# A change to a kernel

A Trainium2 kernel in raw Bass. Each change is traced through the code before it is run; then its result is given, and at the end why.

## The inputs

From the reference program:

~~~python
D_MODEL = 1024
BATCH = 1
SEQ = 1024
DEPTH = 1
N_MEM = 256
ATTN_HEADS = 8
ATTN_KV_HEADS = 2
ATTN_HEAD_DIM = 64
ATTN_WIDTH = ATTN_HEADS * ATTN_HEAD_DIM
ATTN_KV_WIDTH = ATTN_KV_HEADS * ATTN_HEAD_DIM
WINDOW = 128
BLOCK = 128
RET_HEADS = 4
RET_HEAD_DIM = 128
RET_WIDTH = RET_HEADS * RET_HEAD_DIM
RET_CHUNK = 128
MIX_WIDTH = ATTN_WIDTH + RET_WIDTH
IN_COLS = ATTN_WIDTH + 2 * ATTN_KV_WIDTH + 4 * RET_WIDTH
XA_HEADS = 4
XA_HEAD_DIM = D_MODEL // XA_HEADS
D_FF = -(-(8 * D_MODEL) // (3 * 256)) * 256
ROPE_THETA = 10000.0
EPS = 1e-6
kernel_name = "hybrid_swa_retention_memxattn_block"
_drawn_inputs = setup_inputs
def setup_inputs(seed: int = 0) -> dict:
    key = jax.random.key(seed)
    ks = jax.random.split(key, 24)
    f32 = jnp.float32
    def w(k, shape, fan_in):
        return jax.random.normal(k, shape, f32) * (fan_in ** -0.5)
    def gain(k, n):
        return 1.0 + 0.05 * jax.random.normal(k, (DEPTH, n), f32)
    base = 1.0 - jnp.exp2(-5.0 - jnp.arange(RET_HEADS, dtype=f32))
    base_logit = jnp.log(base / (1.0 - base))
    return {
        "x": jax.random.normal(ks[0], (BATCH, SEQ, D_MODEL), f32),
        "mem": jax.random.normal(ks[1], (BATCH, N_MEM, D_MODEL), f32),
        "norm_mix_pre": gain(ks[2], D_MODEL),
        "norm_mix_post": gain(ks[3], D_MODEL),
        "w_in": w(ks[4], (DEPTH, D_MODEL, IN_COLS), D_MODEL),
        "attn_sink": 0.5 * jax.random.normal(ks[5], (DEPTH, ATTN_HEADS), f32),
        "attn_out_norm": gain(ks[6], ATTN_WIDTH),
        "ret_decay_fwd": base_logit[None] + 0.1 * jax.random.normal(ks[7], (DEPTH, RET_HEADS), f32),
        "ret_decay_bwd": base_logit[None] + 0.1 * jax.random.normal(ks[8], (DEPTH, RET_HEADS), f32),
        "ret_gn": gain(ks[9], RET_WIDTH),
        "w_out": w(ks[10], (DEPTH, MIX_WIDTH, D_MODEL), MIX_WIDTH),
        "norm_xa_pre": gain(ks[11], D_MODEL),
        "norm_xa_post": gain(ks[12], D_MODEL),
        "norm_mem": gain(ks[13], D_MODEL),
        "xa_wq": w(ks[14], (DEPTH, D_MODEL, D_MODEL), D_MODEL),
        "xa_wkv": w(ks[15], (DEPTH, D_MODEL, 2 * D_MODEL), D_MODEL),
        "xa_wo": w(ks[16], (DEPTH, D_MODEL, D_MODEL), D_MODEL),
        "norm_ffn_pre": gain(ks[17], D_MODEL),
        "norm_ffn_post": gain(ks[18], D_MODEL),
        "ffn_w_gu": w(ks[19], (DEPTH, D_MODEL, 2 * D_FF), D_MODEL),
        "ffn_w_down": w(ks[20], (DEPTH, D_FF, D_MODEL), D_FF),
    }
def setup_inputs(seed=0):
    import zlib
    import numpy as np
    out = dict(_drawn_inputs(seed))
    spreads = {}
    factors = {'attn_sink': 8.0, 'ret_gn': 2.868}
    for name, (base, spread) in spreads.items():
        noise = np.random.default_rng([zlib.crc32(name.encode()), seed]).standard_normal(out[name].shape)
        drawn = base * np.exp(spread * noise) if base else spread * noise
        out[name] = __import__('jax').numpy.asarray(drawn.astype(out[name].dtype))
    for name, factor in factors.items():
        out[name] = (out[name] * factor).astype(out[name].dtype)
    return out
~~~

## The kernel

This version passes the check below. Parts that the changes do not touch are left out, as marked.

~~~python
from contextlib import ExitStack
import concourse.bass as bass
from concourse import mybir
import numpy as np
F32 = mybir.dt.float32
F32R = mybir.dt.float32r
ALU = mybir.AluOpType
ACT = mybir.ActivationFunctionType
AX = mybir.AxisListType
P = 128
D = 1024
S = 1024
NT = S // P
NK = D // P
N_MEM = 256
NM = N_MEM // P
AH, AKV, AD = 8, 2, 64
G = AH // AKV
RH, RD = 4, 128
# ... lines 20 to 23 left out
C_Q, C_K, C_V = 0, AH * AD, AH * AD + AKV * AD
C_RQ = C_V + AKV * AD
C_RK, C_RV, C_RG = C_RQ + RH * RD, C_RQ + 2 * RH * RD, C_RQ + 3 * RH * RD
IN_COLS = C_RG + RH * RD
ZP = 8
ZW = IN_COLS // ZP
# ... lines 30 to 32 left out
RING = 4
FG = 256
NG = DFF // FG
U_Z = 0
U_O = U_Z + ZP * NK
U_KV = U_O + 2 * NK
U_Q = U_KV + 4 * NK
U_XO = U_Q + 2 * NK
U_F = U_XO + 2 * NK
U_END = U_F + NG * (NK + 4)
TURNED = dict(x=0, qk=16, c=42, mem=58, h2=62, k=78, h3=82)
ACT_EV = dict(x=0, z=16, qk=80, c=93, o=109, mem=125, h2=129, kv=145, k=153, q=157, xo=173, h3=189, end=205)
DVE_EV = dict(x=0, qk=16, c=29, mem=45, h2=49, h3=65, end=81)
TILES = dict(z=0, o=56, kv=70, q=74, xo=88, f=102)
ROPE_A = 9 * NT
ROPE_R = ROPE_A + 5 * NT
# ... lines 49 to 81 left out
def build(nc, x, mem, norm_mix_pre, norm_mix_post, w_in, attn_sink, attn_out_norm, ret_decay_fwd,
# ... lines 83 to 85 left out
    with ExitStack() as ctx:
        def sb(name, shape, dt=F32):
            return ctx.enter_context(nc.sbuf_tensor(name, shape, dt))
        def sem(name):
            return ctx.enter_context(nc.semaphore(name))
# ... lines 91 to 98 left out
        ident = sb("ident", [P, P])
# ... lines 100 to 107 left out
        gain_a = sb("gain_a", [P, D])
        gain_b = sb("gain_b", [P, D])
# ... lines 110 to 122 left out
        rstd = sb("rstd", [P, 64])
# ... lines 124 to 133 left out
        H = overlay(
# ... lines 135 to 139 left out
        t_hi, t_lo, qT, kT, rqT, rkT, sm = (H[n] for n in ("t_hi", "t_lo", "qT", "kT", "rqT", "rkT", "sm"))
# ... lines 141 to 162 left out
        z, ropet, rope_a, rope_b, junk_c, qtab, pTw, powers = (
# ... lines 164 to 168 left out
        na, nr = NT * AD // 2, NT * RD // 2
# ... lines 170 to 175 left out
        w_loaded = [sem(f"w_loaded{i}") for i in range(RING)]
        w_rounded = sem("w_rounded")
        mem_rounded = sem("mem_rounded")
        w_split = sem("w_split")
        w_used = sem("w_used")
        tile_done = sem("tile_done")
        turned = sem("turned")
# ... lines 183 to 188 stand in the diff
        ga_in = sem("ga_in")
        gb_in = sem("gb_in")
        mem_in = sem("mem_in")
        pow_in = sem("pow_in")
        x1_in = [sem(f"x1_in{t}") for t in range(NT)]
        set_up = sem("set_up")
# ... lines 195 to 197 left out
        scaled = sem("scaled")
        added = sem("added")
        roped = sem("roped")
        gate_on = sem("gate_on")
        gated = sem("gated")
# ... lines 203 to 208 left out
        w_tr = sem("w_tr")
        w_pa = sem("w_pa")
# ... lines 211 to 213 left out
        w_a = sem("w_a")
# ... lines 215 to 219 left out
        r_scan = sem("r_scan")
        r_y = sem("r_y")
        r_yc = sem("r_yc")
        r_bn = sem("r_bn")
# ... lines 224 to 229 stand in the diff
        x_nrm = sem("x_nrm")
        x_tr = sem("x_tr")
        x_pa = sem("x_pa")
        x_pd = sem("x_pd")
# ... lines 234 to 249 left out
        x_v = x[0].rearrange("(t p) d -> t p d", p=P)
        out_v = out[0].rearrange("(t p) d -> t p d", p=P)
        def rows(v, lo=0, hi=None):
            return v[0:1, :].partition_broadcast(P) if hi is None else v[0:1, lo:hi].partition_broadcast(P)
        def bank(b, n=512):
            return ps[:, b, 0:n]
        def qk_dst(i):
            g, c = i // 2, slice(i % 2 * 512, (i % 2 + 1) * 512)
            if g < G:
                return qT[:, g, c]
            if g == G:
                return kT[:, c]
            g -= G + 1
            return rqT[:, g, c] if g < RH else rkT[:, g - RH, c]
        block = ctx.enter_context(nc.Block())
        @block.sync
        def _(sp):
            def load(u, k, dst, src, first=False):
                if not first:
                    sp.wait_ge(w_split, u + (k - RING + 1))
                sp.dma_start(dst, src).then_inc(w_loaded[k % RING], 16)
# ... lines 271 to 276 stand in the diff
            with sp.Fori(0, 2) as c:
                piece(c * NK + U_O, wout_v, bass.ts(c, 512), 512)
            with sp.Fori(0, 4) as c:
                piece(c * NK + U_KV, wkv_v, bass.ts(c, 512), 512)
            with sp.Fori(0, 2) as c:
                piece(c * NK + U_Q, wq_v, bass.ts(c, 512), 512)
            with sp.Fori(0, 2) as c:
                piece(c * NK + U_XO, wo_v, bass.ts(c, 512), 512)
            def gate_up(u, g):
                for k in range(NK):
                    load(u, k, raw[:, k % RING, :].rearrange("p (two f) -> p two f", two=2),
# ... lines 288 to 300 left out
            for t in range(NT):
                sp.wait_ge(added, 2 * NT + t + 1)
                sp.dma_start(out_v[t], x1[:, t, :]).then_inc(stored, 16)
            sp.wait_ge(stored, 16 * NT)
        @block.gpsimd
        def _(pool):
            def split(u, u0, k, width, first=False, loads=None, hi=w_hi, lo=w_lo, used=None):
                s = k % RING
                w_used_up = u + (k - RING + 1) if used is None else used
                n = 16 * ((u0 + k) // RING + 1)
                pool.wait_ge(w_loaded[s], n if loads is None else loads * 16 + n)
                if not first:
                    pool.wait_ge(w_used, w_used_up)
                nc.gpsimd.tensor_tensor(hi[:, s, 0:width], raw[:, s, 0:width],
                                        zero[:, 0:1].broadcast_to([P, width]), ALU.add).then_inc(w_rounded, 1)
                pool.wait_ge(w_rounded, u + (k + 1 - (4 * NK if u0 >= U_Q else 0)))
                nc.gpsimd.tensor_tensor(lo[:, s, 0:width], raw[:, s, 0:width], hi[:, s, 0:width].bitcast(F32),
                                        ALU.subtract).then_inc(w_split, 1)
            pool.wait_ge(set_up, 1)
            for k in range(NK):
                split(U_Z, U_Z, k, ZW, k < RING)
            with pool.Fori(1, ZP) as c:
                for k in range(NK):
                    split(c * NK + U_Z, U_Z, k, ZW, loads=c * 2)
            pool.wait_ge(gb_in, 32)
            for t in range(NT):
                pool.wait_ge(gate_on, t + 1)
                g = z[:, t, C_RG:C_RG + RH * RD]
                nc.gpsimd.tensor_tensor(g, g, gain_b[:, 512:1024], ALU.mult).then_inc(gated, 1)
            pool.wait_ge(dk_v, 12)
            pool.wait_ge(sc_ready, NT * AH)
            for h in range(RH):
                if h:
                    pool.wait_ge(r_y, NT * h)
                for f in range(2):
# ... lines 336 to 343 stand in the diff
                    split(u0 + NK, u0 + NK, k, 512, hi=w_hi2, lo=w_lo2, used=u0 + RING)
                for k in range(RING, NK):
                    split(u0 + NK, u0 + NK, k, 512, used=u0 + k + 1)
# ... lines 347 to 352 left out
            output_units(U_O)
            add_rows(0)
            with pool.Fori(0, 4) as c:
# ... lines 356 to 365 left out
            for k in range(NK):
                split(U_F, U_F, k, 512)
                if k == RING - 1:
                    pool.wait_ge(turned, TURNED["h3"] + 2 * NT)
# ... lines 370 to 378 left out
        def _(pe):
# ... lines 380 to 402 left out
            def last_piece(u, seen, hi2, lo2):
                for t in range(NT):
                    pe.wait_ge(act_ev, seen + t + 1)
                    for k in range(NK):
                        if t == 0:
                            pe.wait_ge(w_split, u + k + 1)
                        hi, lo = (hi2, lo2) if k < RING else (w_hi, w_lo)
                        last = three(ps[:, t, :], t_hi[:, k, t * P:(t + 1) * P], t_lo[:, k, t * P:(t + 1) * P],
                                     hi[:, k % RING, :], lo[:, k % RING, :], k == 0, k == NK - 1)
# ... lines 412 to 415 left out
            def turn_rows(t, srcs, b, ready, free):
                ready()
                for half in range(2):
                    free(half)
# ... lines 420 to 426 stand in the diff
                          lambda half: pe.wait_ge(dve_ev, 2 * (t - 4) + half + 1) if t >= 4 else None)
            pe.wait_ge(dve_ev, DVE_EV["qk"])
            with pe.Fori(0, ZP) as c:
                product(c * NK + U_Z, NT, ZW,
                        lambda t: pe.wait_ge(act_ev, c * NT + (ACT_EV["z"] - NT + t + 1)),
                        rows_by_weights(t_hi, t_lo, ZW))
# ... lines 433 to 435 left out
            groups += [(lambda t, o=C_RQ + h * RD: z[:, t, o:o + RD], ROPE_R) for h in range(2 * RH)]
            pe.wait_ge(act_ev, ACT_EV["qk"])
            for i in range(2 * len(groups)):
                src, steps = groups[i // 2]
                pe.wait_ge(roped, steps)
                if i >= 8:
                    if i % 2 == 0:
                        pe.wait_ge(act_ev, ACT_EV["qk"] + (i - 8) // 2 + 1)
                    else:
                        pe.wait_ge(dve_ev, DVE_EV["qk"] + (i - 8) // 2 + 1)
                for j in range(4):
                    last = transpose_to(i % 8, j * P, src(4 * (i % 2) + j))
                last.then_inc(turned, 1)
            pe.wait_ge(act_ev, ACT_EV["c"])
            pe.wait_ge(dve_ev, DVE_EV["c"])
# ... lines 451 to 516 left out
            def outputs(h):
                pe.wait_ge(r_qd, 2 * h + 2)
                pe.wait_ge(r_scan, 14 * (h + 1))
                for n in range(NT):
                    if n % 4 == 0:
# ... lines 522 to 524 left out
                        elif n == 0:
                            pe.wait_ge(w_a, NT)
                    o = ps[:, 6 + n // 4, (n % 4) * P:(n % 4 + 1) * P]
                    terms = [(smt[:, n, :], z[:, n, C_RV + h * RD:C_RV + (h + 1) * RD])]
# ... lines 529 to 535 left out
            chunk_products(0)
            for h in range(RH):
                if h + 1 < RH:
                    chunk_products(h + 1)
# ... lines 540 to 546 stand in the diff
            product(U_O, NT, 512, lambda t: pe.wait_ge(act_ev, ACT_EV["o"] - NT + t + 1),
                    rows_by_weights(t_hi, t_lo, 512))
            last_piece(U_O + NK, ACT_EV["o"], w_hi2, w_lo2)
            def turn_tile(stage, n0, t):
                turn_rows(t, lambda j: y[:, t, j * P:(j + 1) * P], 4 + 2 * (t % 2),
                          lambda: pe.wait_ge(scaled, n0 + t + 1),
                          lambda half: pe.wait_ge(dve_ev, DVE_EV[stage] + 2 * (t - 2) + half + 1) if t >= 2 else None)
# ... lines 554 to 566 stand in the diff
                    kt, mt = divmod(4 * i + j, NM)
                    last = transpose_to(i, j * P, kst[:, mt, kt * P:(kt + 1) * P])
                last.then_inc(turned, 1)
            pe.wait_ge(dve_ev, DVE_EV["h3"])
            pe.wait_ge(act_ev, ACT_EV["q"])
            def features_by_rows(k, t):
                s, m, half = k % RING, t // 2, t % 2
                return (w_hi[:, s, m * P:(m + 1) * P], w_lo[:, s, m * P:(m + 1) * P],
                        t_hi[:, k, half * 512:(half + 1) * 512], t_lo[:, k, half * 512:(half + 1) * 512])
            with pe.Fori(0, 2) as c:
                product(c * NK + U_Q, NT, 512,
                        lambda t: pe.wait_ge(act_ev, c * NT + (ACT_EV["q"] - NT + t + 1)),
                        features_by_rows)
            pe.wait_ge(act_ev, ACT_EV["xo"])
# ... lines 581 to 598 left out
            def mem_values(half):
                pe.wait_ge(x_pa, 4 * (half + 1))
                pe.wait_ge(x_pd, 4 * (half + 1))
                for d in range(NK):
# ... lines 603 to 605 left out
                    for mm in range(NM):
                        last = nc.tensor.matmul(ps[:, 6 + d % 2, :], vM[:, mm, d * P:(d + 1) * P], pTx[:, mm, d // 2, :],
                                                start=mm == 0, stop=mm == NM - 1)
# ... lines 609 to 616 left out
            pe.wait_ge(x_lo, 2 * NK)
            pe.wait_ge(x_exp, XH * NT)
            product(U_XO, NT, 512, lambda t: pe.wait_ge(act_ev, ACT_EV["xo"] - NT + t + 1),
                    rows_by_weights(t_hi, t_lo, 512))
# ... lines 621 to 627 stand in the diff
                    s, ch, half, up = k % RING, t // 4, t // 2 % 2, t % 2
                    w = slice(up * FG + ch * P, up * FG + (ch + 1) * P)
                    return (w_hi[:, s, w], w_lo[:, s, w],
                            t_hi[:, k, half * 512:(half + 1) * 512], t_lo[:, k, half * 512:(half + 1) * 512])
                product(u, 8, 512, lambda t: None if seen is None else pe.wait_ge(dve_ev, seen + (t + 1)), operands)
            def down(u, buf, low, free):
                pe.wait_ge(f_low, low)
                for c in range(2):
# ... lines 636 to 639 left out
                    product(u + 2 * c, NT, 512, lambda t: pe.wait_ge(dve_ev, free(c, t)), operands, nk=2, done=f_bank)
            gate_up(U_F)
            pe.wait_ge(dve_ev, F_EV)
# ... lines 643 to 650 left out
            for n in range(2 * NT):
                t, c = divmod(n, 2)
                pe.wait_ge(dve_ev, F_EV + 20 * (NG - 1) + n - 8 + 1)
# ... lines 654 to 661 left out
        def _(act):
            def square_root(i, src, scratch, n, ready):
                ready()
                nc.scalar.activation(scratch, src, ACT.Square, accum_out=ss[:, i:i + 1]).then_inc(summed, 1)
                act.wait_ge(summed, i + 1)
                nc.scalar.activation(rms[:, i:i + 1], ss[:, i:i + 1], ACT.Sqrt, bias=eps[:, 0:1],
                                     scale=1.0 / n).then_inc(rooted, 1)
            def hi_parts(n, dst, col):
                for half in range(2):
                    act.wait_ge(turned, n + half + 1)
                    b = turn_bank(n + half)
                    nc.scalar.activation(dst[:, 4 * half:4 * half + 4, col:col + P],
                                         bank(b).rearrange("p (k i) -> p k i", k=4), ACT.Copy).then_inc(act_ev, 1)
            def tile_ready(stage, c, t, nbanks, u):
                if t < nbanks - 1:
# ... lines 677 to 687 stand in the diff
            act.dma_start(vpow[:, :], value_powers).then_inc(c_in, 16)
            act.dma_start(ropet[:, :], rope_tables).then_inc(rope_in, 16)
# ... lines 690 to 717 stand in the diff
            act.wait_ge(dk_a, 2)
            nc.scalar.activation(dec_t[:, 2, :], dec_t[:, 1, :], ACT.Ln, bias=one[:, 0:1]).then_inc(dk_a, 1)
            act.wait_ge(dk_v, 9)
            nc.scalar.activation(dtab[:, :, :], dtab[:, :, :], ACT.Exp).then_inc(dk_a, 1)
            act.wait_ge(dk_v, 10)
            nc.scalar.activation(vtab[:, :], vtab[:, :], ACT.Exp).then_inc(dk_a, 1)
            nc.scalar.activation(cdec[:, :], lg[:, :], ACT.Exp, scale=float(P)).then_inc(dk_a, 1)
            act.wait_ge(pow_in, 16)
            for h in range(RH):
# ... lines 727 to 732 stand in the diff
                for j in heads:
                    act.wait_ge(w_small, 2 * s + 1)
                    h = g * G + j
                    p = sm[:, s % 2, j, 0:nk]
# ... lines 737 to 743 left out
            def copy_probs(s, j):
# ... lines 745 to 749 left out
                nc.scalar.activation(pTw[:, j, 0:nk], bank(4 + q % 3, nk), ACT.Copy).then_inc(w_pa, 1)
# ... lines 751 to 763 left out
            def decayed_values(h):
                act.wait_ge(r_kv, NT * h) if h else act.wait_ge(w_tr, G * steps)
                for f in range(2):
                    nc.scalar.activation(vdec[:, :, f, :], z[:, :, C_RV + h * RD:C_RV + (h + 1) * RD], ACT.Copy,
                                         scale=vtab[:, f * RH + h:f * RH + h + 1]).then_inc(r_vd, 1)
            decayed_values(0)
# ... lines 770 to 775 stand in the diff
                                         bank(6 + b).rearrange("p (n e) -> p n e", n=4), ACT.Copy).then_inc(r_yc, 1)
            act.wait_ge(r_qd, 2 * RH)
            act.dma_start(mem_t[:, :, :], mem[0].rearrange("(m p) d -> p m d", p=P)).then_inc(mem_in, 16)
# ... lines 779 to 788 stand in the diff
                act.dma_start(x1[:, t, :], x_v[t]).then_inc(x1_in[t], 16)
# ... lines 790 to 796 stand in the diff
                    for t in range(NT):
                        tile_ready(stage, c, t, NT, c * NK + u0)
                        nc.scalar.activation(dst(c, t), bank(t), ACT.Copy).then_inc(act_ev, 1)
            done = 0
            rounds = 0
            def round_units(n):
                nonlocal rounds
                for _ in range(min(n, 4 * NK - rounds)):
                    u, slot = U_KV + rounds, (U_KV + rounds) % RING
                    act.wait_ge(w_loaded[slot], 16 * (u // RING + 1))
                    act.wait_ge(w_used, u - RING + 1)
                    nc.scalar.activation(w_hi[:, slot, :], raw[:, slot, :], ACT.Copy).then_inc(mem_rounded, 1)
                    rounds += 1
            def sums(seq, i0, items, scratch, added0, extra=0):
                for i in items:
# ... lines 812 to 815 left out
                    else:
                        square_root(i0 + i, x1[:, t, :], scratch, D, lambda: act.wait_ge(added, added0 + t + 1))
# ... lines 818 to 822 left out
            def last_piece_out(stage, i0, scr, added0):
                nonlocal done
                u0 = U_O if stage == "o" else U_XO
                for t in range(NT):
                    tile_ready(stage, 0, t, NT, u0)
                    nc.scalar.activation(y[:, t, 0:512], bank(t), ACT.Copy).then_inc(act_ev, 1)
                done = 0
                for t in range(NT):
                    tile_ready(stage, 1, t, NT, u0 + NK)
                    nc.scalar.activation(y[:, t, 512:1024], bank(t), ACT.Copy).then_inc(act_ev, 1)
                    act.wait_ge(act_ev, ACT_EV[stage] + NT + t + 1)
# ... lines 834 to 842 left out
            for c in range(4):
                round_units(4)
                for t in range(NM):
# ... lines 846 to 850 left out
                    nc.scalar.activation(dst[:, t, (c % 2) * 512:(c % 2 + 1) * 512], bank(2 * (c % 2) + t),
                                         ACT.Copy).then_inc(act_ev, 1)
                for t in (2 * c, 2 * c + 1):
                    hi_parts(TURNED["h2"] + 2 * t, t_hi, t * P)
                round_units(NK * (c + 2) - rounds)
            for i in range(4):
                act.wait_ge(turned, TURNED["k"] + i + 1)
                nc.scalar.activation(kM[:, 2 * i:2 * i + 2, :], bank(i).rearrange("p (k m) -> p k m", k=2),
# ... lines 859 to 865 stand in the diff
                act.wait_ge(x_mx, 2 * t + 2)
                if t >= 2:
                    act.wait_ge(x_tr, 2 * (t - 1))
                for h in range(XH):
                    nc.scalar.activation(px[:, t % 2, h, :], ps[:, 2 * (t % 2) + h // 2, (h % 2) * N_MEM:(h % 2 + 1) * N_MEM],
                                         ACT.Exp, bias=wnm[:, t, h:h + 1], scale=X_SCALE,
# ... lines 872 to 884 stand in the diff
                        act.wait_ge(x_pv, NK * half + d + 1)
                        nc.scalar.activation(t_hi[:, d, half * 512:(half + 1) * 512], bank(6 + d % 2),
                                             ACT.Copy).then_inc(x_hi, 1)
            last_piece_out("xo", I_H3, squares, NT)
            for t in range(NT):
                hi_parts(TURNED["h3"] + 2 * t, t_hi, t * P)
# ... lines 891 to 893 left out
            act.dma_start(gain_a[:, :], rows(norm_ffn_post)).then_inc(ga_in, 16)
            def group(g, seen, first=False):
                def silu(p):
# ... lines 897 to 899 left out
                    nc.scalar.activation(gs[:, p, :], bank(2 * p), ACT.Silu).then_inc(f_silu, 1)
                def high(p):
                    act.wait_ge(dve_ev, seen + (p + 1))
                    nc.scalar.activation(f_hi[:, buf, p // 2, (p % 2) * 512:(p % 2 + 1) * 512], gs[:, p, :],
                                         ACT.Copy).then_inc(f_high, 1)
# ... lines 905 to 917 left out
            for t in range(NT):
                square_root(I_END + t, y[:, t, :], squares, D,
                            lambda: act.wait_ge(dve_ev, F_EV + 20 * (NG - 1) + 2 * t + 2))
        @block.vector
        def _(dve):
            def invert(i):
                dve.wait_ge(rooted, i + 1)
                nc.vector.reciprocal(rstd[:, i:i + 1], rms[:, i:i + 1]).then_inc(inverted, 1)
                dve.wait_ge(inverted, i + 1)
            def lo_parts(hi_count, n, hi, lo, col):
                for half in range(2):
                    dve.wait_ge(act_ev, hi_count + half + 1)
                    b = turn_bank(n + half)
                    nc.vector.tensor_tensor(lo[:, 4 * half:4 * half + 4, col:col + P],
                                            bank(b).rearrange("p (k i) -> p k i", k=4),
                                            hi[:, 4 * half:4 * half + 4, col:col + P].bitcast(F32),
                                            ALU.subtract).then_inc(dve_ev, 1)
            nc.vector.memset(zero[:, :], 0.0).then_inc(set_up, 1)
            nc.vector.memset(eps[:, :], EPS).then_inc(set_up, 1)
            nc.vector.memset(one[:, :], 1.0).then_inc(set_up, 1)
            dve.wait_ge(ga_in, 16)
            for t in range(NT):
                invert(t)
                nc.vector.scalar_tensor_tensor(out=z[:, t, 0:D], in0=z[:, t, 0:D], scalar=rstd[:, t:t + 1],
                                               in1=gain_a[:, :], op0=ALU.mult, op1=ALU.mult).then_inc(scaled, 1)
# ... lines 943 to 947 left out
            for c0, c1, d, cos, sin, pieces in ((C_Q, C_V, AD, cos_a, sin_a, 2), (C_RQ, C_RV, RD, cos_r, sin_r, 6)):
# ... lines 949 to 951 left out
                for t in range(NT):
                    dve.wait_ge(act_ev, ACT_EV["z"] + NT * (pieces - 1) + t + 1)
                    if n:
                        dve.wait_ge(roped, n)
# ... lines 956 to 958 left out
                    nc.vector.tensor_tensor(a.rearrange("p h two d -> p (h two) d"),
                                            v.rearrange("p h two d -> p (h two) d"), cb, ALU.mult).then_inc(roped, 1)
                    nc.vector.tensor_tensor(b[:, :, 0, :], v[:, :, 1, :], sb_, ALU.mult).then_inc(roped, 1)
                    nc.vector.tensor_tensor(b[:, :, 1, :], v[:, :, 0, :], sb_, ALU.mult).then_inc(roped, 1)
                    dve.wait_ge(roped, n + 3)
# ... lines 964 to 967 left out
                    for h0, h1, o in outs:
                        nc.vector.tensor_tensor(o[:, :, 0, :], a[:, h0:h1, 0, :], b[:, h0:h1, 0, :],
                                                ALU.subtract).then_inc(roped, 1)
# ... lines 971 to 980 stand in the diff
                                           op0=ALU.min, op1=ALU.subtract).then_inc(dk_v, 1)
            dve.wait_ge(pow_in, 16)
            dve.wait_ge(dk_v, 1)
            for h in range(RH):
                nc.vector.tensor_scalar(dtab[:, h, :], powers[:, P:2 * P], lg[:, RH + h:RH + h + 1], None,
                                        ALU.mult).then_inc(dk_v, 1)
                dve.wait_ge(dk_v, 2 + 2 * h)
                nc.vector.scalar_tensor_tensor(out=dtab[:, h, :], in0=powers[:, 0:P], scalar=lg[:, h:h + 1],
                                               in1=dtab[:, h, :], op0=ALU.mult, op1=ALU.add).then_inc(dk_v, 1)
            nc.vector.tensor_tensor(vtab[:, :], vpow[:, :], lg[:, :], ALU.mult).then_inc(dk_v, 1)
            dve.wait_ge(dk_a, 4)
# ... lines 992 to 997 stand in the diff
                off = P if n == 0 else 0
                for j in range(G):
                    q = G * s + j
# ... lines 1001 to 1004 left out
                    nc.vector.tensor_tensor_reduce(sm[:, s % 2, j, 0:nk], bank(j, nk), band[:, off:off + nk],
# ... lines 1006 to 1008 left out
                nc.vector.scalar_tensor_tensor(out=wnm[:, n, hs], in0=wmx[:, n, hs], scalar=-A_SCALE, in1=nsink[:, hs],
                                               op0=ALU.mult, op1=ALU.min).then_inc(w_small, 1)
                dve.wait_ge(w_small, 2 * s + 1)
                nc.vector.tensor_tensor(wds[:, n, hs], sink[:, hs], wnm[:, n, hs], ALU.add).then_inc(w_small, 1)
            def copy_probs(s, j):
# ... lines 1014 to 1018 left out
                nc.vector.tensor_copy(pTw[:, j, 0:nk], bank(4 + q % 3, nk)).then_inc(w_pd, 1)
# ... lines 1020 to 1023 left out
            for s in range(steps):
# ... lines 1025 to 1028 left out
                if s % AKV == AKV - 1:
# ... lines 1030 to 1036 left out
                    nc.vector.tensor_tensor(z[:, n, C_Q:C_K].rearrange("p (h d) -> p h d", h=AH),
                                            bank(7).rearrange("p (h d) -> p h d", h=AH),
                                            wrd[:, n, :].unsqueeze(2).broadcast_to([P, AH, AD]), ALU.mult).then_inc(w_a, 1)
            def decay_scores(h):
                for b in range(2):
# ... lines 1042 to 1044 left out
                    nc.vector.tensor_tensor(smt[:, 4 * b:4 * b + 4, :], bank(b).rearrange("p (n i) -> p n i", n=4),
                                            dtab[:, h, :].unsqueeze(1).broadcast_to([P, 4, P]), ALU.mult).then_inc(r_sm, 1)
            def recurrences(h):
                k = 14 * h
                for i in range(NT - 1):
                    for f, n in ((0, i), (1, NT - 1 - i)):
# ... lines 1051 to 1055 left out
                        else:
                            dve.wait_ge(r_scan, k - 1)
                            nc.vector.scalar_tensor_tensor(out=dst, in0=states[:, n, f, :],
                                                           scalar=cdec[:, f * RH + h:f * RH + h + 1], in1=prod,
                                                           op0=ALU.mult, op1=ALU.add).then_inc(r_scan, 1)
                        k += 1
            def statistics(h):
                k = 2 * NT * h
                for n in range(NT):
                    dve.wait_ge(r_yc, 2 * h + n // 4 + 1)
                    nc.vector.bn_stats(st6[:, h * NT + n, :], z[:, n, C_RQ + h * RD:C_RQ + (h + 1) * RD]).then_inc(r_bn, 1)
                for n in range(NT):
# ... lines 1068 to 1101 stand in the diff
                invert(2 * NT + m)
                nc.vector.scalar_tensor_tensor(out=mem_t[:, m, :], in0=mem_t[:, m, :],
                                               scalar=rstd[:, 2 * NT + m:2 * NT + m + 1], in1=gain_b[:, :],
                                               op0=ALU.mult, op1=ALU.mult).then_inc(scaled, 1)
            def norm_steps(i0, items, added0, fresh):
                for i in items:
                    kind, t = SEQ[i]
                    invert(i0 + i)
                    r = rstd[:, i0 + i:i0 + i + 1]
                    if kind == "post":
                        after_product(t, r, added0, fresh)
                    else:
                        nc.vector.scalar_tensor_tensor(out=y[:, t, :], in0=x1[:, t, :], scalar=r, in1=gain_b[:, :],
                                                       op0=ALU.mult, op1=ALU.mult).then_inc(scaled, 1)
            posts = 0
            def after_product(t, r, added0, fresh):
                nonlocal posts
                posts += 1
                nc.vector.scalar_tensor_tensor(out=y[:, t, :], in0=y[:, t, :], scalar=r, in1=gain_a[:, :],
                                               op0=ALU.mult, op1=ALU.mult).then_inc(r_post, 1)
            def norm_stage(i0, stage, added0, fresh):
# ... lines 1123 to 1130 left out
                for t in range(stage == "h3", NT):
                    base = H2_HI(t) if stage == "h2" else ACT_EV["h3"] + 2 * t
                    lo_parts(base, TURNED[stage] + 2 * t, t_hi, t_lo, t * P)
            dve.wait_ge(ga_in, 32)
            dve.wait_ge(gb_in, 64)
            norm_stage(I_H2, "h2", 0, True)
            def mem_max(t):
                dve.wait_ge(x_sc, t + 1)
                b = 2 * (t % 2)
                nc.vector.tensor_reduce(wmx[:, t, 0:XH],
                                        ps[:, b:b + 2, :].rearrange("p b (h m) -> p (b h) m", h=2), AX.X,
                                        ALU.max).then_inc(x_mx, 1)
                dve.wait_ge(x_mx, 2 * t + 1)
# ... lines 1144 to 1157 stand in the diff
                nc.vector.tensor_copy(pTx[:, :, 2:4, (t % 4) * P:(t % 4 + 1) * P],
                                      bank(5).rearrange("p (h m i) -> p m h i", h=2, m=2)).then_inc(x_pd, 1)
                if t % 4 == 3:
                    half = t // 4
                    for d in range(NK):
                        dve.wait_ge(x_hi, NK * half + d + 1)
                        c = slice(half * 512, (half + 1) * 512)
                        nc.vector.tensor_tensor(t_lo[:, d, c], bank(6 + d % 2), t_hi[:, d, c].bitcast(F32),
                                                ALU.subtract).then_inc(x_lo, 1)
            dve.wait_ge(ga_in, 48)
            dve.wait_ge(gb_in, 80)
            norm_stage(I_H3, "h3", NT, False)
            def group(g, u):
                def prod(p):
# ... lines 1172 to 1176 left out
                    nc.vector.tensor_tensor(gs[:, p, :], gs[:, p, :], bank(2 * p + 1), ALU.mult).then_inc(dve_ev, 1)
# ... lines 1178 to 1190 left out
            def accumulate(d, u, before):
                for c in range(2):
                    for t in range(NT):
# ... lines 1194 to 1197 left out
                        if c == 0 and t == 0:
                            dve.wait_ge(dve_ev, before)
                        v = y[:, t, c * 512:(c + 1) * 512]
                        nc.vector.tensor_tensor(v, bank(t), v, ALU.add).then_inc(dve_ev, 1)
# ... lines 1202 to 1246 left out
~~~

## The check

Each version is built for the chip and then run in the instruction-level simulator with its race detector on. The run must end, and the outputs must be finite and agree with the reference within bounds. A version can fail by a data race, a semaphore race, a deadlock, NaN or inf, wrong values, a read of memory that it has not written, or a refusal by the build. The simulator fills memory that was never written with NaN and refuses most reads of bytes that still belong to an earlier tile.

## Change 1, to the kernel above

~~~diff
--- before.py
+++ after.py
@@ -183,6 +183,7 @@
         act_ev = sem("act_ev")
         dve_ev = sem("dve_ev")
         x_in = [sem(f"x_in{t}") for t in range(NT)]
+        ident_in = sem("ident_in")
         c_in = sem("c_in")
         band_in = sem("band_in")
         rope_in = sem("rope_in")
@@ -224,6 +225,8 @@
         r_rt = sem("r_rt")
         r_post = sem("r_post")
         r_n = sem("r_n")
+        a_n = sem("a_n")
+        mixed = sem("mixed")
         x_sc = sem("x_sc")
         x_mx = sem("x_mx")
         x_exp = sem("x_exp")
@@ -271,6 +274,10 @@
             def piece(u, view, cols, width, first=False):
                 for k in range(NK):
                     load(u, k, raw[:, k % RING, 0:width], view[k, :, cols], first and k < RING)
+                    if first and k == RING - 1:
+                        for t in range(1, NT):
+                            sp.dma_start(z[:, t, 0:D], x_v[t]).then_inc(x_in[t], 16)
+            sp.dma_start(z[:, 0, 0:D], x_v[0]).then_inc(x_in[0], 16)
             piece(U_Z, win_v, slice(0, ZW), ZW, True)
             with sp.Fori(1, ZP) as c:
                 piece(c * NK + U_Z, win_v, bass.ds(c * ZW, ZW), ZW)
@@ -336,8 +343,14 @@
                     nc.gpsimd.tensor_tensor(qdec[:, f, :, :], rqT[:, h, :].rearrange("p (n i) -> p n i", n=NT),
                                             qtab[:, h, f, :].unsqueeze(1).broadcast_to([P, NT, P]),
                                             ALU.mult).then_inc(r_qd, 1)
+            for k in range(RING):
+                split(U_O, U_O, k, 512)
+            for t in range(NT):
+                pool.wait_ge(r_n, 1 + RH * (t + 1))
+                v = z[:, t, C_RQ:C_RQ + RH * RD]
+                nc.gpsimd.tensor_tensor(v, v, z[:, t, C_RG:C_RG + RH * RD], ALU.mult).then_inc(mixed, 1)
             def output_units(u0):
-                for k in range(NK):
+                for k in range(RING if u0 == U_O else 0, NK):
                     split(u0, u0, k, 512)
                 pool.wait_ge(summed, 2 * NT + NM)
                 for k in range(RING):
@@ -420,7 +433,7 @@
                     for j in range(4):
                         last = transpose_to(b + half, j * P, srcs(4 * half + j))
                     last.then_inc(turned, 1)
-            pe.wait_ge(c_in, 16 * 5)
+            pe.wait_ge(ident_in, 16)
             for t in range(NT):
                 turn_rows(t, lambda j: z[:, t, j * P:(j + 1) * P], 2 * (t % 4),
                           lambda: pe.wait_ge(scaled, t + 1),
@@ -540,7 +553,7 @@
                 outputs(h)
             for t in range(NT):
                 turn_rows(t, lambda j: z[:, t, (C_Q if j < 4 else C_RQ) + (j % 4) * P:][:, 0:P], 2 * (t % 4),
-                          lambda: pe.wait_ge(scaled, NT + t + 1),
+                          lambda: (pe.wait_ge(a_n, t + 1), pe.wait_ge(mixed, t + 1)),
                           lambda half: pe.wait_ge(dve_ev, DVE_EV["c"] + 2 * (t - 4) + half + 1) if t >= 4 else (
                               pe.wait_ge(r_yc, 2 * RH)))
             pe.wait_ge(dve_ev, DVE_EV["mem"])
@@ -554,13 +567,13 @@
             pe.wait_ge(act_ev, ACT_EV["mem"])
             for t in range(NM):
                 turn_rows(t, lambda j: mem_t[:, t, j * P:(j + 1) * P], 4 + 2 * t,
-                          lambda: pe.wait_ge(scaled, 2 * NT + t + 1), lambda half: None)
+                          lambda: pe.wait_ge(scaled, NT + t + 1), lambda half: None)
             pe.wait_ge(dve_ev, DVE_EV["h2"])
             for c in range(4):
                 product(c * NK + U_KV, NM, 512, lambda t: pe.wait_ge(act_ev, kv_seen(c - 2, t)) if c >= 2 else None,
                         rows_by_weights(m_hi, m_lo, 512), b0=2 * (c % 2))
-                turn_tile("h2", 2 * NT + NM, 2 * c)
-                turn_tile("h2", 2 * NT + NM, 2 * c + 1)
+                turn_tile("h2", NT + NM, 2 * c)
+                turn_tile("h2", NT + NM, 2 * c + 1)
             pe.wait_ge(act_ev, kv_seen(3, 1))
             for i in range(4):
                 for j in range(4):
@@ -621,7 +634,7 @@
             last_piece(U_XO + NK, ACT_EV["xo"], w_hi2, w_lo2)
             pe.wait_ge(act_ev, ACT_EV["h3"])
             for t in range(NT):
-                turn_tile("h3", 3 * NT + NM, t)
+                turn_tile("h3", 2 * NT + NM, t)
             pe.wait_ge(dve_ev, DVE_EV["end"])
             def gate_up(u, seen=None):
                 def operands(k, t):
@@ -677,11 +690,14 @@
                     act.wait_ge(tile_done, c * (nbanks - 1) + (TILES[stage] + t + 1))
                 else:
                     act.wait_ge(w_used, u + NK)
-            for t in range(NT):
-                act.dma_start(z[:, t, 0:D], x_v[t]).then_inc(x_in[t], 16)
-                if t == 0:
-                    act.dma_start(gain_a[:, :], rows(norm_mix_pre)).then_inc(ga_in, 16)
-                    act.dma_start(ident[:, :], identity).then_inc(c_in, 16)
+            act.dma_start(gain_a[:, :], rows(norm_mix_pre)).then_inc(ga_in, 16)
+            act.dma_start(ident[:, :], identity).then_inc(ident_in, 16)
+            act.wait_ge(set_up, 3)
+            for t in range(NT):
+                square_root(t, z[:, t, 0:D], z[:, t, D:2 * D], D, lambda: act.wait_ge(x_in[t], 16))
+                if t:
+                    hi_parts(TURNED["x"] + 2 * (t - 1), t_hi, (t - 1) * P)
+            hi_parts(TURNED["x"] + 2 * (NT - 1), t_hi, (NT - 1) * P)
             act.dma_start(sink[:, :], rows(attn_sink)).then_inc(c_in, 16)
             act.dma_start(dec[:, 0:RH], rows(ret_decay_fwd)).then_inc(c_in, 16)
             act.dma_start(dec[:, RH:2 * RH], rows(ret_decay_bwd)).then_inc(c_in, 16)
@@ -690,28 +706,15 @@
             act.dma_start(band[:, :], band_mask).then_inc(band_in, 16)
             act.dma_start(gain_b[:, 0:512], rows(attn_out_norm)).then_inc(gb_in, 16)
             act.dma_start(gain_b[:, 512:1024], rows(ret_gn)).then_inc(gb_in, 16)
-            act.wait_ge(set_up, 3)
-            for t in range(NT):
-                square_root(t, z[:, t, 0:D], z[:, t, D:2 * D], D, lambda: act.wait_ge(x_in[t], 16))
-                if t:
-                    hi_parts(TURNED["x"] + 2 * (t - 1), t_hi, (t - 1) * P)
-            hi_parts(TURNED["x"] + 2 * (NT - 1), t_hi, (NT - 1) * P)
-            with act.Fori(0, ZP) as c:
+            act.wait_ge(scaled, NT)
+            act.dma_start(gain_a[:, :], rows(norm_mix_post)).then_inc(ga_in, 16)
+            with act.Fori(0, ZP - 1) as c:
                 for t in range(NT):
                     tile_ready("z", c, t, NT, c * NK + U_Z)
                     nc.scalar.activation(z[:, t, bass.ds(c * ZW, ZW)], bank(t, ZW), ACT.Copy).then_inc(act_ev, 1)
-            act.wait_ge(scaled, NT)
-            act.dma_start(gain_a[:, :], rows(norm_mix_post)).then_inc(ga_in, 16)
-            act.wait_ge(act_ev, ACT_EV["qk"])
-            for t in range(NT):
-                g = z[:, t, C_RG:C_RG + RH * RD]
-                nc.scalar.activation(g, g, ACT.Silu).then_inc(gate_on, 1)
             act.wait_ge(roped, ROPE_R)
             act.dma_start(powers[:, :], decay_powers).then_inc(pow_in, 16)
-            for i in range(0, 26, 2):
-                act.wait_ge(turned, TURNED["qk"] + i + 1)
-                nc.scalar.activation(qk_dst(i), bank(i % 8), ACT.Copy).then_inc(act_ev, 1)
-            act.wait_ge(c_in, 16 * 5)
+            act.wait_ge(c_in, 16 * 4)
             nc.scalar.activation(dec_t[:, 0, :], dec[:, :], ACT.Abs).then_inc(dk_a, 1)
             act.wait_ge(dk_a, 1)
             nc.scalar.activation(dec_t[:, 1, :], dec_t[:, 0, :], ACT.Exp, scale=-1.0).then_inc(dk_a, 1)
@@ -727,6 +730,16 @@
                 for f in range(2):
                     nc.scalar.activation(qtab[:, h, f, :], powers[:, (2 + f) * P:(3 + f) * P], ACT.Exp,
                                          scale=lg[:, f * RH + h:f * RH + h + 1]).then_inc(dk_a, 1)
+            for t in range(NT):
+                tile_ready("z", ZP - 1, t, NT, (ZP - 1) * NK + U_Z)
+                nc.scalar.activation(z[:, t, (ZP - 1) * ZW:ZP * ZW], bank(t, ZW), ACT.Copy).then_inc(act_ev, 1)
+            for i in range(0, 26, 2):
+                act.wait_ge(turned, TURNED["qk"] + i + 1)
+                nc.scalar.activation(qk_dst(i), bank(i % 8), ACT.Copy).then_inc(act_ev, 1)
+            act.wait_ge(act_ev, ACT_EV["qk"])
+            for t in range(NT):
+                g = z[:, t, C_RG:C_RG + RH * RD]
+                nc.scalar.activation(g, g, ACT.Silu).then_inc(gate_on, 1)
             def exponentials(s, heads):
                 n, g = divmod(s, AKV)
                 nk = width(n)
@@ -770,6 +783,9 @@
             for h in range(RH):
                 if h + 1 < RH:
                     decayed_values(h + 1)
+                if h == 0:
+                    for t in range(NT):
+                        square_root(NT + t, z[:, t, 0:512], junk_c[:, 0:512], 512, lambda: act.wait_ge(w_a, t + 1))
                 for b in range(2):
                     act.wait_ge(r_y, NT * h + 4 * (b + 1))
                     nc.scalar.activation(z[:, 4 * b:4 * b + 4, C_RQ + h * RD:C_RQ + (h + 1) * RD],
@@ -779,10 +795,9 @@
             act.wait_ge(r_bn, 2 * RH * NT)
             nc.scalar.activation(rsd[:, :], mv[:, :, 1], ACT.Sqrt, bias=eps[:, 0:1]).then_inc(r_rt, 1)
             for t in range(NT):
-                square_root(NT + t, z[:, t, 0:512], junk_c[:, 0:512], 512, lambda: act.wait_ge(w_a, t + 1))
-            for t in range(NT):
                 hi_parts(TURNED["c"] + 2 * t, t_hi, t * P)
-            act.wait_ge(scaled, 2 * NT)
+            act.wait_ge(a_n, NT)
+            act.wait_ge(mixed, NT)
             act.wait_ge(turned, TURNED["mem"])
             act.dma_start(gain_b[:, :], rows(norm_mem)).then_inc(gb_in, 16)
             for t in range(NT):
@@ -790,7 +805,7 @@
             for m in range(NM):
                 square_root(2 * NT + m, mem_t[:, m, :], squares, D,
                             lambda: act.wait_ge(mem_in, 16))
-            act.wait_ge(scaled, 2 * NT + NM)
+            act.wait_ge(scaled, NT + NM)
             act.dma_start(gain_b[:, :], rows(norm_xa_pre)).then_inc(gb_in, 16)
             def product_out(stage, u0, dst):
                 with act.Fori(0, 2) as c:
@@ -859,7 +874,7 @@
                                      ACT.Copy).then_inc(act_ev, 1)
             act.wait_ge(added, NT)
             act.dma_start(gain_a[:, :], rows(norm_xa_post)).then_inc(ga_in, 16)
-            act.wait_ge(scaled, 3 * NT + NM)
+            act.wait_ge(scaled, 2 * NT + NM)
             act.dma_start(gain_b[:, :], rows(norm_ffn_pre)).then_inc(gb_in, 16)
             product_out("q", U_Q, lambda c, t: qX[:, bass.ds(c * 4 + t // 2, 1), (t % 2) * 512:(t % 2 + 1) * 512])
             def mem_exp(t):
@@ -872,13 +887,13 @@
                                          accum_out=wrs[:, t, h:h + 1]).then_inc(x_exp, 1)
             mem_exp(0)
             for t in range(NT):
-                if t + 1 < NT:
-                    mem_exp(t + 1)
                 act.wait_ge(x_tr, 2 * t + 1)
                 if t >= 4:
                     act.wait_ge(x_pv, NK)
                 nc.scalar.activation(pTx[:, :, 0:2, (t % 4) * P:(t % 4 + 1) * P],
                                      bank(4).rearrange("p (h m i) -> p m h i", h=2, m=2), ACT.Copy).then_inc(x_pa, 1)
+                if t + 1 < NT:
+                    mem_exp(t + 1)
                 if t % 4 == 3:
                     half = t // 4
                     for d in range(NK):
@@ -971,10 +986,7 @@
                         nc.vector.tensor_tensor(o[:, :, 1, :], a[:, h0:h1, 1, :], b[:, h0:h1, 1, :],
                                                 ALU.add).then_inc(roped, 1)
                     n += 3 + 2 * len(outs)
-            for i in range(1, 26, 2):
-                dve.wait_ge(turned, TURNED["qk"] + i + 1)
-                nc.vector.tensor_copy(qk_dst(i), bank(i % 8)).then_inc(dve_ev, 1)
-            dve.wait_ge(c_in, 16 * 5)
+            dve.wait_ge(c_in, 16 * 4)
             nc.vector.tensor_scalar(nsink[:, :], sink[:, :], -1.0, None, ALU.mult).then_inc(w_den, 1)
             dve.wait_ge(dk_a, 3)
             nc.vector.scalar_tensor_tensor(out=lg[:, :], in0=dec[:, :], scalar=0.0, in1=dec_t[:, 2, :],
@@ -992,6 +1004,9 @@
             nc.vector.tensor_scalar(dtab[:, :, :], dtab[:, :, :], R_SCALE, None, ALU.mult).then_inc(dk_v, 1)
             dve.wait_ge(dk_a, 14)
             nc.vector.tensor_scalar(qtab[:, :, :, :], qtab[:, :, :, :], R_SCALE, None, ALU.mult).then_inc(dk_v, 1)
+            for i in range(1, 26, 2):
+                dve.wait_ge(turned, TURNED["qk"] + i + 1)
+                nc.vector.tensor_copy(qk_dst(i), bank(i % 8)).then_inc(dve_ev, 1)
             def maxima(s):
                 n, g = divmod(s, AKV)
                 nk = width(n)
@@ -1068,34 +1083,29 @@
                     dve.wait_ge(r_bn, k + n + 1)
                     nc.vector.bn_aggr(mv[:, h * NT + n, :], st6[:, h * NT + n, :]).then_inc(r_bn, 1)
             dve.wait_ge(dk_v, 12)
+            dve.wait_ge(gb_in, 32)
             for h in range(RH):
                 decay_scores(h)
                 recurrences(h)
+                for t in range(2 * h, 2 * h + 2):
+                    invert(NT + t)
+                    a = z[:, t, 0:512]
+                    nc.vector.scalar_tensor_tensor(out=a, in0=a, scalar=rstd[:, NT + t:NT + t + 1],
+                                                   in1=gain_b[:, 0:512], op0=ALU.mult, op1=ALU.mult).then_inc(a_n, 1)
                 if h:
                     statistics(h - 1)
             statistics(RH - 1)
             dve.wait_ge(r_rt, 1)
             nc.vector.reciprocal(rrs[:, :], rsd[:, :]).then_inc(r_n, 1)
             dve.wait_ge(r_n, 1)
-            dve.wait_ge(gb_in, 32)
-            k = 1
             for t in range(NT):
                 for h in range(RH):
                     v = z[:, t, C_RQ + h * RD:C_RQ + (h + 1) * RD]
                     i = h * NT + t
                     nc.vector.tensor_scalar(v, v, mv[:, i, 0:1], rrs[:, i:i + 1], ALU.subtract, ALU.mult).then_inc(r_n, 1)
-                k += RH
-                invert(NT + t)
-                a = z[:, t, 0:512]
-                nc.vector.scalar_tensor_tensor(out=a, in0=a, scalar=rstd[:, NT + t:NT + t + 1], in1=gain_b[:, 0:512],
-                                               op0=ALU.mult, op1=ALU.mult).then_inc(r_n, 1)
-                k += 1
-                dve.wait_ge(r_n, k)
-                dve.wait_ge(gated, t + 1)
-                v = z[:, t, C_RQ:C_RQ + RH * RD]
-                nc.vector.tensor_tensor(v, v, z[:, t, C_RG:C_RG + RH * RD], ALU.mult).then_inc(scaled, 1)
-                if t:
-                    lo_parts(ACT_EV["c"] + 2 * (t - 1), TURNED["c"] + 2 * (t - 1), t_hi, t_lo, (t - 1) * P)
+                if t >= 2:
+                    lo_parts(ACT_EV["c"] + 2 * (t - 2), TURNED["c"] + 2 * (t - 2), t_hi, t_lo, (t - 2) * P)
+            lo_parts(ACT_EV["c"] + 2 * (NT - 2), TURNED["c"] + 2 * (NT - 2), t_hi, t_lo, (NT - 2) * P)
             lo_parts(ACT_EV["c"] + 2 * (NT - 1), TURNED["c"] + 2 * (NT - 1), t_hi, t_lo, (NT - 1) * P)
             dve.wait_ge(gb_in, 48)
             for m in range(NM):
@@ -1144,14 +1154,14 @@
                 nc.vector.tensor_scalar(wnm[:, t, 0:XH], wmx[:, t, 0:XH], -X_SCALE, None, ALU.mult).then_inc(x_mx, 1)
             mem_max(0)
             for t in range(NT):
-                if t + 1 < NT:
-                    mem_max(t + 1)
                 dve.wait_ge(x_exp, XH * (t + 1))
                 nc.vector.reciprocal(wrd[:, t, 0:XH], wrs[:, t, 0:XH]).then_inc(x_nrm, 1)
                 dve.wait_ge(x_nrm, 2 * t + 1)
                 nc.vector.tensor_tensor(px[:, t % 2, :, :], px[:, t % 2, :, :],
                                         wrd[:, t, 0:XH].unsqueeze(2).broadcast_to([P, XH, N_MEM]),
                                         ALU.mult).then_inc(x_nrm, 1)
+                if t + 1 < NT:
+                    mem_max(t + 1)
                 dve.wait_ge(x_tr, 2 * t + 2)
                 if t >= 4:
                     dve.wait_ge(x_pv, NK)
~~~

### Trace

1. The hunks in order.
- New semaphores `ident_in`, `a_n`, `mixed`.
- SP now loads x into `z[:, t, 0:D]`: tile 0 first, tiles 1..7 after raw slot 3.
- Pool: four `U_O` splits move ahead of eight new `mixed` multiplies on `z`; `output_units(U_O)` starts at k=4.
- PE: `ident_in` for `c_in`; tile c waits `a_n` and `mixed`; later `scaled` thresholds drop by NT.
- ACT: x statistics move ahead of the constant loads; decay tables are built before the last z piece; Silu follows the qk copies; the 512-wide `square_root` calls move into head 0; `mem_exp(t+1)` follows the `pTx` copy.
- DVE: qk copies follow the decay tables; attention normalisation moves into the head loop; `lo_parts` lags two tiles; `mem_max(t+1)` moves later.

2. Do the x loads reach their readers? `x_in[t]` gets 16 from SP and `square_root(t, ...)` waits 16. In the first `piece`, k=0..3 pass without a wait, the seven x loads are issued at k=3, and only k=4 waits `w_split` 1. Pool needs `set_up` 1 and the raw load for that, not x. The loads cannot be trapped behind a wait.

3. Constants. `c_in` now has sink, two halves of `dec`, and `vpow`: 4 x 16 = 64, matching `16 * 4` on ACT and DVE. Identity alone increments `ident_in` by 16. The first ACT `hi_parts` needs PE transposes, but identity and `gain_a` are queued before it. The second `gain_a` load waits `scaled` 8, after every first reader. Counts close.

4. Could building the decay tables before the last z piece deadlock? ACT's Fori runs c=0..6, so `act_ev` reaches 16 + 56 = 72. Retention rotation needs `16 + 8*5 + t + 1`, at most 64, so `ROPE_R` = 72 + 40 = 112 is reachable. ACT loads `powers`. DVE then gives `dk_v` 1, eight `dtab` steps to 9, and `vtab` at 10. ACT passes 9 and 10, taking `dk_a` to 4, 5, 6, then eight `qtab` writes to 14. DVE's waits at 4 and 14 pass. PE meanwhile can stall on `w_split`, which Pool raises, or on `act_ev`, which ACT resumes. No cycle.

5. The last piece: `tile_ready("z", 7, t, 8, 56)` waits `tile_done` 49 + t + 1, or `w_used` 64 for t=7. `act_ev` ends at 80 = `ACT_EV["qk"]`. PE's piece waits still see the same sequence. Thirteen qk copies give 93 = `ACT_EV["c"]`; DVE's thirteen give 29 = `DVE_EV["c"]`. Silu touches `C_RG` columns, which no qk transpose reads.

6. Pool order. `U_O` = 64, k=0 waits `w_used` 61, then `w_rounded` 65; k=3 gives 68. `output_units` continues at k=4, waiting `w_used` 65, so no unit is repeated or skipped. `mixed` depends on `r_n`, hence on DVE, ACT and PE `outputs`, none of which needs `U_O` splits beyond these. For `U_XO` the range starts at 0. No deadlock.

7. Is `mixed` ordered after its inputs? DVE's `r_n` is 1 after the reciprocal, then 4 per tile: t=0 needs 5, t=3 needs 17, t=7 needs 33. All match `1 + RH * (t + 1)`. The gate half was written by Pool's own `gated` multiply. The explicit `gated` wait on DVE is gone. The Trainium skill (GPSIMD Engine Reference) warns that consecutive Pool instructions do not synchronise different cores. Here Pool passes waits on `w_rounded` raised by later Pool instructions. The access is covered.

8. The attention half. DVE at head h handles t=2h and 2h+1, covering 0..7. `invert(8 + t)` waits `rooted`, which follows ACT's read of the tile, so the in-place multiply cannot overtake it. ACT's square roots take i=8..15 in order, after 0..7 and before 16, 17, so `summed`, `rooted` and `inverted` stay sequential. `gb_in` 32 is awaited.

9. Can head 0 lock? DVE runs `decay_scores(0)` and `recurrences(0)`, then waits for ACT. ACT first does `decayed_values(1)`, needing `r_kv` 8 from PE's head 0 products, then waits `w_a`, which DVE finished before the head loop. ACT then finishes all eight square roots before any `r_y` wait. PE `outputs(0)` needs `r_scan` 14, already given. No cycle appears.

10. The earlier use of `junk_c` is the awkward access: its placement is left out. `pTw` readers are over, since `r_kv` follows them on PE; `powers` readers are over too. `qtab` is still read by Pool for heads 1..3. `mem_t` is loaded only after `r_qd` reaches 8, which suggests that `mem_t` takes over what qdec reads, and in the old code `junk_c` was written while that load ran, so the two are disjoint there. The printed lines show no overlap of `junk_c` with `qtab`; the layout itself stays unseen.

11. Tile c turns. PE waits `a_n` t+1, `mixed` t+1 and, for t<4, `r_yc` 8. For t=4 it waits `dve_ev` 29 + 2, supplied by `lo_parts(0)` in DVE's trip t=2. That one needs `mixed` 1, given after trip 0. The tail runs tiles 6 and 7, ending at 45 = `DVE_EV["mem"]`.

12. Reloading `gain_b` and x1: ACT waits `a_n` 8, `mixed` 8 and `turned` 58. Pool's gain reads precede `mixed` on its queue. `scaled` now runs 8, 10, 18, 26; waits `NT + NM`, `2 * NT + NM` and the turn offsets agree.

13. Cross attention. For t=0, DVE waits `x_exp` 4, normalises, then takes maxima of 1; ACT copies pTx 0 after `x_tr` 1, then exponentiates 1 on `x_mx` 4. For t=3, DVE does `mem_max(4)` before `x_tr` 8, as formerly, and ACT does `mem_exp(4)` before the `x_hi` loop, so `x_exp` 20 does not wait for it. For t=7 neither look-ahead runs. `px` reuse keeps `x_tr` 2*(t-1). PE's order of scores is left out, but DVE normalises before needing more scores, a looser demand.

14. Nothing printed fails. The riskiest access is the early `junk_c` write, beside Pool's `mixed` read, which step 7 closes by the later `w_rounded` waits. The forecast is a pass, with the residual doubt in the unseen overlay.

Verdict before the run: it passes the check (chance of passing: 81 in 100).

### Result

The version passed the check.

## Why change 1 passed

A near version failed with a data race:

~~~text
RaceCondition: Single-core race (core 0)
WRITE(pTw) without proper synchronization with prior op WRITE(powers) that updates pow_in to 32, but this WRITE only waited on pow_in >= 16. The prior op is SDMA packets on HWDGE queue of Activation (qActDynamicHW) engines 0,1,2,3,4,5,6,7,8,9,10,11,12,13,14,15 (#12 on engine 0).
Prior Instruction I-6041 : ACT DMACopy wait:S[roped]>=112 out=[dt.float32@powers_set:[[512, 128], [1, 512]]] in=[dt.float32@const_decay_powers_dram_set:[[512, 128], [1, 512]]] queue=qActDynamicHW mode=Copy oob_is_err=True cce_op=AluOpType.bypass single_packet=False ant_dge_precooked=True  update:S[pow_in]+=16
[cut]
~~~

From that version to this one:

~~~diff
--- before.py
+++ after.py
@@ -741,6 +741,4 @@
                 g = z[:, t, C_RG:C_RG + RH * RD]
                 nc.scalar.activation(g, g, ACT.Silu).then_inc(gate_on, 1)
-            act.wait_ge(roped, ROPE_R)
-            act.dma_start(powers[:, :], decay_powers).then_inc(pow_in, 16)
             def exponentials(s, heads):
                 n, g = divmod(s, AKV)
~~~

The version passed. One place where it could easily have broken is the moved decay-table block, because the message shows that `powers` and `pTw` conflict: they share bytes.

`powers` is now loaded once, after `act.wait_ge(roped, ROPE_R)`, where `ROPE_R` is 72 + 40 = 112. That load takes `pow_in` to 16. ACT and DVE both wait `pow_in` 16 before they read `powers`, so the load is complete before either writes `pTw`. The readers are ordered too: ACT passes `dk_v` 9 and 10 after DVE's `dtab` reads, and DVE passes `dk_a` 14 after ACT's eight `qtab` reads.

The near version kept the wait and load a second time after the Silu loop. That DMA takes `pow_in` to 32 while every printed wait asks for 16, so nothing printed orders it before the `pTw` copies. The message names this pair: "WRITE(pTw)" against "WRITE(powers)", "only waited on pow_in >= 16". The message is cut and does not show which engine's copy was caught.

The deciding rule comes from the message. The Trainium skill agrees: a DMA's data has landed once its full increment has arrived.

The trace in hindsight. The forecast was right. Step 4 carried most of the weight: it ran the moved table block and its counts recount correctly (72, 112, `dk_v` 10, `dk_a` 14). It checked for a cycle and did not take up the `pow_in` 16 waits that keep `pTw` clear of the load. Step 10 noted only that the `powers` readers were over, so the near version's hazard was not named.

Steps 10 and 13 rested on left-out lines (the overlay; PE's score order), and step 9 skipped the body of `chunk_products`. The pass settles these for the simulator's run; nothing on a chip was run.

To carry over. When a DMA-filled table is moved earlier and its bytes are reused by another buffer, check that the old load is gone and that the semaphore total equals what the waits before the reuse ask for.
